# A change to a kernel

A Trainium2 kernel in Tile. Each change is traced through the code before it is run; then its result is given, and at the end why.

## The inputs

From the reference program:

~~~python
D_MODEL = 1024
BATCH = 1
SEQ = 1024
DEPTH = 1
DEC_BATCH = 8
DEC_SEQ = 8
PAST_LEN = 8192
PAGE_SIZE = 128
D_MIX = 2 * D_MODEL
HG_WIDTH = D_MIX // 2
HG_DK = 128
HG_DV = 128
HG_HEADS = HG_WIDTH // HG_DV
HG_CHUNK = 16
M_WIDTH = D_MIX - HG_WIDTH
M_HEADDIM = 64
M_HEADS = M_WIDTH // M_HEADDIM
M_DSTATE = 128
M_GROUPS = 2
M_CONV = 4
M_CHUNK = 128
M_CONV_DIM = M_WIDTH + 2 * M_GROUPS * M_DSTATE
D_FF = 4 * D_MODEL
NORM_EPS = 1e-5
SPLITS = (HG_HEADS * HG_DK, HG_HEADS * HG_DK, HG_WIDTH, HG_WIDTH, M_WIDTH, M_CONV_DIM, M_HEADS)
D_IN_PROJ = sum(SPLITS)
SPLIT_POINTS = tuple(sum(SPLITS[:i + 1]) for i in range(len(SPLITS) - 1))
kernel_name = 'hymba_hgrn2_ssd_decoder_step'
_drawn_inputs = setup_inputs
def setup_inputs(seed: int = 0) -> dict:
    key = jax.random.key(seed)
    ks = jax.random.split(key, 24)
    nrm = jax.random.normal
    dt0 = jnp.exp(jax.random.uniform(ks[10], (DEPTH, M_HEADS), minval=math.log(1e-3), maxval=math.log(1e-1)))
    return {
        'x_prompt': nrm(ks[0], (BATCH, SEQ, D_MODEL), jnp.float32),
        'x_sample': nrm(ks[1], (DEC_BATCH, DEC_SEQ, D_MODEL), jnp.float32),
        'state_hgrn': 0.5 * nrm(ks[2], (DEPTH, DEC_BATCH, HG_HEADS, HG_DK, HG_DV), jnp.float32),
        'state_ssm': 0.3 * nrm(ks[3], (DEPTH, DEC_BATCH, M_HEADS, M_HEADDIM, M_DSTATE), jnp.float32),
        'state_conv': nrm(ks[4], (DEPTH, DEC_BATCH, M_CONV - 1, M_CONV_DIM), jnp.float32),
        'hg_lb_logits': 0.1 * nrm(ks[5], (DEPTH + 1, HG_HEADS * HG_DK), jnp.float32),
        'ln1': 1.0 + 0.02 * nrm(ks[6], (DEPTH, D_MODEL), jnp.float32),
        'w_in': nrm(ks[7], (DEPTH, D_MODEL, D_IN_PROJ), jnp.float32) * D_MODEL ** -0.5,
        'hg_norm': 1.0 + 0.02 * nrm(ks[8], (DEPTH, HG_HEADS, HG_DV), jnp.float32),
        'conv_w': nrm(ks[9], (DEPTH, M_CONV, M_CONV_DIM), jnp.float32) * M_CONV ** -0.5,
        'conv_b': 0.02 * nrm(ks[11], (DEPTH, M_CONV_DIM), jnp.float32),
        'dt_bias': dt0 + jnp.log(-jnp.expm1(-dt0)),
        'a_log': jnp.log(jax.random.uniform(ks[12], (DEPTH, M_HEADS), minval=1.0, maxval=16.0)),
        'd_skip': 1.0 + 0.1 * nrm(ks[13], (DEPTH, M_HEADS), jnp.float32),
        'm_norm': 1.0 + 0.02 * nrm(ks[14], (DEPTH, M_WIDTH), jnp.float32),
        'w_out': nrm(ks[15], (DEPTH, D_MIX, D_MODEL), jnp.float32) * D_MIX ** -0.5,
        'ln2': 1.0 + 0.02 * nrm(ks[16], (DEPTH, D_MODEL), jnp.float32),
        'w_up': nrm(ks[17], (DEPTH, D_MODEL, D_FF), jnp.float32) * D_MODEL ** -0.5,
        'w_down': nrm(ks[18], (DEPTH, D_FF, D_MODEL), jnp.float32) * D_FF ** -0.5,
        'ln_f': 1.0 + 0.02 * nrm(ks[19], (D_MODEL,), jnp.float32),
    }
def setup_inputs(seed=0):
    import zlib
    import numpy as np
    out = dict(_drawn_inputs(seed))
    spreads = {}
    factors = {'hg_norm': 8.0, 'm_norm': 4.87, 'ln2': 3.599, 'ln_f': 2.845}
    for name, (base, spread) in spreads.items():
        noise = np.random.default_rng([zlib.crc32(name.encode()), seed]).standard_normal(out[name].shape)
        drawn = base * np.exp(spread * noise) if base else spread * noise
        out[name] = __import__('jax').numpy.asarray(drawn.astype(out[name].dtype))
    for name, factor in factors.items():
        out[name] = (out[name] * factor).astype(out[name].dtype)
    return out
~~~

## The kernel

This version passes the check below. Parts that the changes do not touch are left out, as marked.

~~~python
from contextlib import ExitStack
import concourse.bass as bass
import concourse.tile as tile
from concourse import mybir
F32 = mybir.dt.float32
F32R = mybir.dt.float32r
U32 = mybir.dt.uint32
AF = mybir.ActivationFunctionType
ALU = mybir.AluOpType
AX = mybir.AxisListType
PSUM = bass.MemoryType.PSUM
DRAM = bass.MemoryType.DRAM
P = 128
D = 1024
KO = D // P
SEQ = 1024
NB = 8
TS = 8
NS = NB * TS
T = SEQ + NS
NC = SEQ // P
NT = NC + 1
DFF = 4096
NH = 8
MH = 16
HD = 64
XBC = 1536
C_Q, C_F, C_I, C_G, C_Z, C_X, C_DT = 0, 1024, 2048, 3072, 4096, 5120, 6656
# ... lines 29 to 43 left out
def bc(ap, axis, n):
    a = ap.unsqueeze(axis)
    shape = list(a.shape)
    shape[axis] = n
    return a.broadcast_to(shape)
class Kernel:
# ... lines 50 to 52 left out
    def nm(self, s):
        self.uid += 1
        return f"{s}_{self.uid}"
# ... lines 56 to 61 left out
    def setup(self):
        nc, a = self.nc, self.a
        nc.scalar.preload_act_table_set("natural_log_exp_and_others")
        cst = self.cst = self.ctx.enter_context(self.tc.tile_pool(name="cst", bufs=1))
        self.dr = self.ctx.enter_context(self.tc.tile_pool(name="dr", bufs=1, space=DRAM))
        self.w = self.ctx.enter_context(self.tc.tile_pool(name="w", bufs=3))
        self.io = self.ctx.enter_context(self.tc.tile_pool(name="io", bufs=4))
        self.ps = self.ctx.enter_context(self.tc.tile_pool(name="ps", bufs=3, space=PSUM))
# ... lines 70 to 77 left out
        self.szd = dr.tile([T, D], F32, name="szd")
# ... lines 79 to 83 left out
        self.xtd = dr.tile([T, D], F32, name="xtd")
        self.bcd = dr.tile([4, P, T], F32, name="bcd")
        self.btd = dr.tile([2, T, P], F32, name="btd")
        self.cumd = dr.tile([P, P], F32, name="cumd")
# ... lines 88 to 96 left out
    def params(self):
        nc, a, cst = self.nc, self.a, self.cst
        if True:
            pp = cst
            rows = pp.tile([100, P], F32, name="prows")
# ... lines 102 to 133 left out
    def rstd(self, pool, ss, n, count, name):
        nc = self.nc
        rows = ss.shape[0]
        ms = pool.tile([rows, n], F32, name=self.nm(name + "m"), tag=name + "m")
        y = pool.tile([rows, n], F32, name=self.nm(name + "y"), tag=name + "y")
        t = pool.tile([rows, n], F32, name=self.nm(name + "t"), tag=name + "t")
        nc.vector.tensor_scalar(out=ms, in0=ss, scalar1=1.0 / count, scalar2=EPS, op0=ALU.mult, op1=ALU.add)
        nc.scalar.activation(y, ms, AF.Ln)
        nc.scalar.activation(y, y, AF.Exp, scale=-0.5)
# ... lines 143 to 147 left out
    def sigmoid_from_exp(self, t):
# ... lines 149 to 151 left out
        nc.scalar.activation(t, t, AF.Exp, scale=-1.0)
# ... lines 153 to 170 left out
    def split(self, hi, lo, x, engine=None):
        nc = self.nc
        nc.scalar.copy(hi, x)
        (engine or nc.vector).tensor_tensor(out=lo, in0=x, in1=hi.bitcast(F32), op=ALU.subtract)
    def mm3(self, ps, sh, sl, mh, ml, start, stop):
        nc = self.nc
        nc.tensor.matmul(ps, sh, mh, start=start, stop=False)
        nc.tensor.matmul(ps, sh, ml, start=False, stop=False)
        return nc.tensor.matmul(ps, sl, mh, start=False, stop=stop)
# ... lines 180 to 183 left out
    def stacked(self, pool, x, n, name):
# ... lines 185 to 187 left out
        nc.vector.tensor_tensor(out=out[NS:P], in0=x[NS:P], in1=out[NS:P].bitcast(F32), op=ALU.subtract)
        return out
    def per_sequence(self, pool, hi, lo, name, tag=None):
# ... lines 191 to 193 left out
        gp.tensor_tensor(out=oh, in0=bc(hi.bitcast(F32), 1, NB), in1=bc(self.seqm, 2, P), op=ALU.mult)
        gp.tensor_tensor(out=ol, in0=bc(lo[0:NS].bitcast(F32), 1, NB), in1=bc(self.seqm[0:NS], 2, P), op=ALU.mult)
# ... lines 196 to 204 left out
    def mm_stacked(self, ps, st, mh, ml):
        self.nc.tensor.matmul(ps, st, mh, start=True, stop=False)
        self.nc.tensor.matmul(ps, st[0:NS], ml, start=False, stop=True)
    def gemm_fm(self, wt, xh, xl, nk, evac, wcol=0, blocks=BLOCKS, tag="mm"):
        cols = slice(wcol, wcol + P)
        for n0, n in blocks:
            ps = self.ps.tile([P, 512], F32, name=self.nm("mm"), tag=tag, bufs=3)
            for k in range(nk):
                hi, lo = wt(k)
                self.mm3(ps[:, :n], hi[:, cols], lo[:, cols], xh(k, n0, n), xl(k, n0, n), k == 0, k == nk - 1)
            evac(ps, n0, n)
    def gemm_fm_k(self, wt, xh, xl, nk, evac, tag, blocks=BLOCKS):
        ps = [self.ps.tile([P, 512], F32, name=self.nm("mk"), tag=tag, bufs=3) for _ in blocks]
        for k in range(nk):
            hi, lo = wt(k)
# ... lines 220 to 227 left out
    def token_tile(self, s0, i):
        nc, a = self.nc, self.a
        rows = P if i < NC else NS
        R = slice(0, rows)
        sl = slice(i * P, i * P + rows)
# ... lines 233 to 235 left out
        nc.scalar.activation(sq[R], x[R], AF.Square, accum_out=ss[R])
        r = self.rstd(s0, ss[R], 1, D, f"r{rows}")
        rb = s0.tile([P, P], F32, name=self.nm("rb"), tag="rb", bufs=2)
        nc.vector.tensor_scalar(out=rb[R], in0=self.ones[R], scalar1=r, scalar2=None, op0=ALU.mult)
        xT = s0.tile([P, KO, P], F32, name=self.nm("xT"), tag="xT", bufs=2)
        for hf in range(2):
            pt = self.ps.tile([P, 4, P], F32, name=self.nm("tp"), tag="tp", bufs=2)
            for j in range(4):
                k = 4 * hf + j
                nc.tensor.transpose(pt[:, j, R], x[R, k * P:(k + 1) * P], self.ident[R, R])
            if hf == 0 or i > 1:
                nc.scalar.copy(xT[:, 4 * hf:4 * hf + 4, R], pt[:, :, R])
            else:
                nc.vector.tensor_copy(xT[:, 4 * hf:4 * hf + 4, R], pt[:, :, R])
        pb = self.ps.tile([P, 512], F32, name=self.nm("pb"), tag="sm", bufs=3)
        nc.tensor.matmul(pb[:, R], rb[R], self.ident[R, R], start=True, stop=True)
        h = s0.tile([P, KO, P], F32, name=self.nm("h"), tag="h", bufs=2)
        for k in range(KO):
            nc.vector.scalar_tensor_tensor(out=h[:, k, R], in0=xT[:, k, R], scalar=self.ln1[:, k:k + 1],
                                           in1=pb[:, R], op0=ALU.mult, op1=ALU.mult)
            nc.scalar.copy(self.hh[k][:, sl], h[:, k, R])
            nc.gpsimd.tensor_tensor(out=self.hl[k][:, sl], in0=h[:, k, R], in1=self.hh[k][:, sl].bitcast(F32),
                                    op=ALU.subtract)
            if i == NC:
                nc.scalar.copy(self.hh[k][:, T:], self.hl[k][:, sl].bitcast(F32))
        for c, s_ in self.places(i):
            nc.sync.dma_start(self.xTd[:, :, c].rearrange("k p t -> p k t"), xT[:, :, s_])
    def places(self, i):
        if i < NC:
            c = i // 4 * TH + i % 4 * P
            return [(slice(c, c + P), slice(0, P))]
        n = NS // 2
        return [(slice(h * TH + SEQ // 2, (h + 1) * TH), slice(h * n, (h + 1) * n)) for h in range(2)]
    def tm_weight(self, cols):
        nc, w = self.nc, self.w
        tot = sum(n for _, n in cols)
        parts = []
        for hf in range(2):
            raw = w.tile([P, 4, tot], F32, name=self.nm("wr"), tag="wr", bufs=2)
            o = 0
            for c0, n in cols:
                nc.sync.dma_start(raw[:, :, o:o + n], self.a["w_in"][0, hf * 512:(hf + 1) * 512, c0:c0 + n]
                                  .rearrange("(k p) c -> p k c", p=P))
# ... lines 279 to 285 stand in the diff
        for k in range(KO):
            hi, lo = wt(k)
            if i < NC:
                self.mm3(ps[:, :tot], self.hh[k][:, sl], self.hl[k][:, sl], hi, lo, k == 0, k == KO - 1)
            else:
# ... lines 291 to 302 stand in the diff
        if j == 0:
            self.token_tile(s0, 0)
        wt = wt or self.tm_weight([(C_I + v0, v1 - v0)])
        for i in range(NT):
            if j == 0 and i > 0:
# ... lines 308 to 333 stand in the diff
            xs = a["x_sample"].rearrange("b t d -> (b t) d")
            self.xin = []
            for i in range(NT):
                x = s0.tile([P, D], F32, name=self.nm("x"), tag="x", bufs=4)
                if i < NC:
# ... lines 339 to 342 left out
                if i == 0:
                    wt = self.tm_weight([(C_DT, MH), (C_I, 260 - MH)])
                    self.first_gain(s0)
                if i == 3:
                    dtb = s0.tile([P, MH], F32, name="dtb", bufs=1)
                    nc.sync.dma_start(dtb, a["dt_bias"][0].partition_broadcast(P))
                    nega = s0.tile([P, MH], F32, name="nega", bufs=1)
# ... lines 350 to 356 stand in the diff
        nc = self.nc
        crow = s0.tile([24, XBC], F32, name="crow", bufs=1)
        nc.sync.dma_start(crow, self.a["state_conv"][0].rearrange("b j c -> (b j) c"))
        pt = self.ps.tile([P, 12, 24], F32, name="phist", tag="tp", bufs=2)
        for f in range(12):
# ... lines 362 to 364 left out
    def dt_math(self, s0, nega):
        nc, cst = self.nc, self.cst
        dt = self.dtt
        m = s0.tile([P, NT, MH], F32, name="dtm", bufs=1)
        e = s0.tile([P, NT, MH], F32, name="dte", bufs=1)
        u = s0.tile([P, NT, MH], F32, name="dtu", bufs=1)
# ... lines 371 to 373 left out
        nc.scalar.activation(e, e, AF.Exp)
        nc.vector.tensor_scalar(out=u, in0=e, scalar1=1.0, scalar2=None, op0=ALU.add)
        nc.vector.tensor_tensor(out=m, in0=m, in1=e, op=ALU.add)
        l = s0.tile([P, NT, MH], F32, name="dtl", bufs=1)
        nc.scalar.activation(l, u, AF.Ln)
        nc.vector.tensor_scalar(out=u, in0=u, scalar1=-1.0, scalar2=None, op0=ALU.add)
        nc.vector.tensor_tensor(out=e, in0=e, in1=u, op=ALU.subtract)
# ... lines 381 to 383 left out
        nc.scalar.activation(nega, nega, AF.Exp)
        la = s0.tile([P, NT, MH], F32, name="la", bufs=1)
        nc.vector.tensor_tensor(out=la, in0=dt, in1=bc(nega, 1, NT), op=ALU.mult)
        nc.vector.tensor_scalar(out=la, in0=la, scalar1=-1.0, scalar2=None, op0=ALU.mult)
        self.tri = cst.tile([P, P], F32, name="tri")
        nc.gpsimd.affine_select(out=self.tri, in_=self.ones, pattern=[[1, P]], compare_op=ALU.is_ge,
                                fill=0.0, base=0, channel_multiplier=-1)
        self.sameb = cst.tile([NS, NB, TS], F32, name="sameb")
        ones3 = self.ones[0:NS, 0:NS].rearrange("p (b t) -> p b t", b=NB)
        nc.gpsimd.affine_select(out=self.sameb, in_=ones3, pattern=[[-TS, NB], [0, TS]],
                                compare_op=ALU.is_ge, fill=0.0, base=0, channel_multiplier=1)
        nc.gpsimd.affine_select(out=self.sameb, in_=self.sameb, pattern=[[TS, NB], [0, TS]],
                                compare_op=ALU.is_ge, fill=0.0, base=TS - 1, channel_multiplier=-1)
        self.trib = cst.tile([NS, NS], F32, name="trib")
        nc.gpsimd.tensor_tensor(out=self.trib, in0=self.sameb.rearrange("p b t -> p (b t)"),
                                in1=self.tri[0:NS, 0:NS], op=ALU.mult)
        sameb = self.sameb.rearrange("p b t -> p (b t)")
        pc = self.ps.tile([P, 512], F32, name="pcum", tag="sm", bufs=3)
        nc.tensor.matmul(pc[:, 0:P], self.tri, la[:, 0:NC, :].rearrange("p c h -> p (c h)"), start=True, stop=True)
        nc.tensor.matmul(pc[0:NS, P:P + MH], self.trib, la[0:NS, NC, :], start=True, stop=True)
        nc.tensor.matmul(pc[:, 256:256 + P], self.ones, la[:, 0:NC, :].rearrange("p c h -> p (c h)"),
                         start=True, stop=True)
        nc.tensor.matmul(pc[0:NS, 256 + P:256 + P + MH], sameb, la[0:NS, NC, :], start=True, stop=True)
        self.cum = cst.tile([P, NT, MH], F32, name="cum")
        self.te = cst.tile([P, NT, MH], F32, name="te")
        self.fs = cst.tile([P, NT, MH], F32, name="fs")
        self.cd = cst.tile([P, NC, MH], F32, name="cd")
        cum, te = self.cum, self.te
        nc.vector.tensor_copy(cum[:, 0:NC, :], pc[:, 0:P].rearrange("p (c h) -> p c h", h=MH))
        nc.vector.tensor_copy(cum[0:NS, NC, :], pc[0:NS, P:P + MH])
        nc.vector.tensor_tensor(out=te[:, 0:NC, :], in0=pc[:, 256:256 + P].rearrange("p (c h) -> p c h", h=MH),
                                in1=cum[:, 0:NC, :], op=ALU.subtract)
        nc.vector.tensor_tensor(out=te[0:NS, NC, :], in0=pc[0:NS, 256 + P:256 + P + MH], in1=cum[0:NS, NC, :],
                                op=ALU.subtract)
        nc.scalar.activation(self.cd, pc[:, 256:256 + P].rearrange("p (c h) -> p c h", h=MH), AF.Exp)
        for sl in ((slice(0, P), slice(0, NC)), (slice(0, NS), slice(NC, NT))):
            nc.scalar.activation(te[sl[0], sl[1], :], te[sl[0], sl[1], :], AF.Exp)
            nc.scalar.activation(self.fs[sl[0], sl[1], :], cum[sl[0], sl[1], :], AF.Exp)
        self.cds = cst.tile([P, MH // 2, NB], F32, name="cds")
# ... lines 423 to 427 left out
        nc.gpsimd.affine_select(out=sm2, in_=ones3, pattern=[[-NS, 2], [-TS, NB]],
                                compare_op=ALU.is_ge, fill=0.0, base=0, channel_multiplier=1)
        nc.gpsimd.affine_select(out=sm2, in_=sm2, pattern=[[NS, 2], [TS, NB]],
                                compare_op=ALU.is_ge, fill=0.0, base=TS - 1, channel_multiplier=-1)
        nc.gpsimd.tensor_tensor(out=self.seqm, in0=sm2[:, 0], in1=sm2[:, 1], op=ALU.add)
        lae = s0.tile([NS, MH, HD], F32, name="lae", bufs=1)
        nc.gpsimd.tensor_copy(lae, bc(la[0:NS, NC, :], 2, HD))
        pd = self.ps.tile([P, 512], F32, name="pcds", tag="sm", bufs=3)
        for hp in range(MH // 2):
            nc.tensor.matmul(pd[:, hp * NB:(hp + 1) * NB], lae[:, 2 * hp:2 * hp + 2, :].rearrange("p h d -> p (h d)"),
                             bm, start=True, stop=True)
        nc.scalar.activation(self.cds, pd[:, 0:MH // 2 * NB].rearrange("p (a b) -> p a b", b=NB), AF.Exp)
        pt = self.ps.tile([P, 512], F32, name="pcumT", tag="tp", bufs=2)
        nc.tensor.transpose(pt[:, 0:P], cum[:, 0:NC, :].rearrange("p c h -> p (c h)"), self.ident)
        nc.tensor.transpose(pt[0:MH, P:P + NS], cum[0:NS, NC, :], self.ident[0:NS, 0:NS])
        ct = s0.tile([P, P + NS], F32, name="cumT", bufs=1)
        nc.vector.tensor_copy(ct[:, 0:P], pt[:, 0:P])
        nc.vector.tensor_copy(ct[0:MH, P:P + NS], pt[0:MH, P:P + NS])
        nc.sync.dma_start(self.cumd, ct[:, 0:P])
        nc.sync.dma_start(self.cumsd, ct[0:MH, P:P + NS])
    def ssd(self):
        nc, a = self.nc, self.a
        with ExitStack() as es:
            g = self.g = es.enter_context(self.tc.tile_pool(name="sd", bufs=2, reuse_waits="tile"))
# ... lines 452 to 469 stand in the diff
                    nc.tensor.transpose(pt[0:27, j * P:(j + 1) * P], self.cs[:, 4 * q + j, :], self.ident)
                crow = self.c2("ms", [P, 512])
                nc.scalar.copy(crow[0:27, :], pt[0:27, :])
# ... lines 473 to 485 stand in the diff
    def em(self, name, shape):
        return self.g.tile(shape, F32, name=self.nm(name), tag="em", bufs=4)
    def conv_tile(self, f):
        nc, a, g = self.nc, self.a, self.g
        xh, xl = self.hslice()
        wt = self.weight(a["w_in"][0, :, C_X + f * P:C_X + (f + 1) * P], KO, P)
        prev = [None]
        def evac(p_, n0, n):
# ... lines 494 to 511 left out
            nc.scalar.activation(acc[:, 0:w], raw[:, 0:w], AF.Identity, scale=self.cw[:, 0, f:f + 1],
                                 bias=self.cb[:, f:f + 1])
# ... lines 514 to 517 left out
            nc.scalar.activation(e[:, 0:w], acc[:, 0:w], AF.Exp, scale=-1.0)
# ... lines 519 to 526 left out
            if f >= 8:
                nc.sync.dma_start(self.bcd[f - 8][:, n0:n0 + n], act[:, 0:n])
            if f < 10:
                dst = self.xtd[:, f * P:(f + 1) * P] if f < 8 else self.btd[f - 8]
# ... lines 531 to 534 left out
                    nc.tensor.transpose(pt[:, j, :], act[:, j * P:(j + 1) * P], self.ident)
                if q:
                    nc.tensor.transpose(pt[0:q, nch, :], act[:, m:n], self.ident)
                nc.scalar.copy(tok[:, 0:nch], pt[:, 0:nch])
                nc.sync.dma_start(dst[n0:n0 + m, :].rearrange("(c p) d -> p c d", p=P), tok[:, 0:nch])
                if q:
# ... lines 541 to 598 stand in the diff
        for j in range(4):
            nc.tensor.transpose(pt[:, j, :], st[:, j * P:(j + 1) * P], self.ident)
        so = self.c2("ms", [P, 4, P])
        nc.scalar.copy(so, pt)
        nc.sync.dma_start(a["o_smp"][0, 0, 8 * gi:8 * gi + 8].rearrange("(j h) p n -> (h p) j n", h=2), so)
    def ssd_x(self, x, rows, c, h0):
        nc = self.nc
# ... lines 606 to 618 stand in the diff
        nc.scalar.activation(y[r_], y[r_], AF.Copy, scale=r)
        pt = self.ps.tile([P, 4, P], F32, name=self.nm("pyt"), tag="tp", bufs=2)
        for j in range(4):
            nc.tensor.transpose(pt[:, j, 0:rows], y[r_, j * P:(j + 1) * P], self.ident[0:rows, 0:rows])
        ms = self.c2("ms", [P, 4, P])
        nc.vector.tensor_tensor(out=ms[:, :, 0:rows], in0=pt[:, :, 0:rows], in1=bc(self.mn[:, 4 * gi:4 * gi + 4], 2, rows),
                                op=ALU.mult)
        for c, s_ in self.places(col // P):
            nc.sync.dma_start(self.mixd[KO + 4 * gi:KO + 4 * gi + 4, :, c].rearrange("k p t -> p k t"), ms[:, :, s_])
    def ssd_sample(self, gi):
        nc, a, g, ps = self.nc, self.a, self.g, self.ps
        h0 = gi * 8
        R = slice(0, NS)
        bt = g.tile([P, 2, NS], F32, name=self.nm("bcs"), tag="bcs", bufs=1)
        nc.sync.dma_start(bt[:, 0, :], self.bcd[gi][:, SEQ:T])
        nc.sync.dma_start(bt[:, 1, :], self.bcd[2 + gi][:, SEQ:T])
        btok = g.tile([P, P], F32, name=self.nm("bts"), tag="bts", bufs=1)
        for r in (0, NS):
            nc.sync.dma_start(btok[r:r + NS], self.btd[gi][SEQ:T, :])
        bth, btl = self.hilo(g, btok, P, "bt")
        bmh, bml = self.per_sequence(g, bth, btl, "bm", "em")
        pc = ps.tile([P, 512], F32, name=self.nm("pcbs"), tag="sm", bufs=3)
        nc.tensor.matmul(pc[R, 0:NS], bt[:, 0, :], bt[:, 1, :], start=True, stop=True)
        cbs = g.tile([NS, NS], F32, name=self.nm("cbs"), tag="cbs")
        nc.vector.tensor_tensor(out=cbs, in0=pc[R, 0:NS], in1=self.trib, op=ALU.mult)
        em = self.em("ems", [P, 8, P])
        ev = em[R, :, 0:NS]
        nc.sync.dma_start(ev, self.cumsd[h0:h0 + 8, :].partition_broadcast(NS))
        sz = self.c2("sz", [P, 512])
# ... lines 648 to 658 stand in the diff
        nc.vector.tensor_tensor(out=x[R], in0=py[R], in1=x[R], op=ALU.add)
        nc.sync.dma_start(te[NS:P], te[R])
        ted = self.stacked(g, te.rearrange("p h d -> p (h d)"), 512, "ted")
        cts = self.beside(g, bt[:, 1, :], "cts", "bts")
        yf = self.c2("ms", [P, 4, P])
        nc.gpsimd.memset(yf, 0.0)
        for j in range(4):
            hh = h0 + 2 * j
            s0 = self.em("ss0", [P, NB, P])
            nc.sync.dma_start(s0, a["state_ssm"][0, :, hh:hh + 2].rearrange("b h p n -> (h p) b n"))
            for hf in range(2):
                pt = ps.tile([P, 4, P], F32, name=self.nm("pst"), tag="tp", bufs=2)
                for q in range(4):
                    nc.tensor.transpose(pt[:, q, :], s0[:, 4 * hf + q, :], self.ident)
                sth, stl = (g.tile([P, 4, P], F32R, name=self.nm("stb"), tag=t, bufs=2) for t in ("ct", "btok"))
                self.split(sth, stl, pt)
                pi = ps.tile([P, 4, P], F32, name=self.nm("pis"), tag="sm", bufs=3)
                nc.tensor.matmul(pi, cts, sth, start=True, stop=False)
                nc.tensor.matmul(pi, cts, stl, start=False, stop=True)
                self.own_sequence(yf[:, j, :], pi, 4 * hf)
            nc.gpsimd.tensor_tensor(out=s0, in0=s0, in1=bc(self.cds[:, hh // 2, :], 2, P), op=ALU.mult)
            for hf in range(2):
                pd = ps.tile([P, 4, P], F32, name=self.nm("pds"), tag="sm", bufs=3)
                self.mm_stacked(pd, ted[:, j * P:(j + 1) * P], bmh[:, 4 * hf:4 * hf + 4, :],
                                bml[:, 4 * hf:4 * hf + 4, :])
# ... lines 684 to 689 stand in the diff
        nc.vector.tensor_tensor(out=yi[R], in0=yv[R], in1=yi[R], op=ALU.add)
        nc.vector.tensor_tensor(out=yi[R], in0=yi[R], in1=bc(self.fs[R, NC, h0:h0 + 8], 2, HD), op=ALU.mult)
        nc.gpsimd.tensor_tensor(out=x[R], in0=x[R], in1=yi[R], op=ALU.add)
        self.ssd_out(gi, x.rearrange("p h d -> p (h d)"), sz, NS, SEQ)
    def hslice(self):
        return (lambda k, n0, n: self.hh[k][:, n0:n0 + n]), (lambda k, n0, n: self.hl[k][:, n0:n0 + n])
    def hgrn(self, hs):
        nc, a = self.nc, self.a
        with ExitStack() as es:
# ... lines 699 to 705 left out
            nc.gpsimd.affine_select(out=m3, in_=self.tri.rearrange("p (b t) -> p b t", b=4),
                                    pattern=[[32, 4], [0, 32]], compare_op=ALU.is_ge, fill=0.0, base=31,
                                    channel_multiplier=-1)
            nc.gpsimd.affine_select(out=m3, in_=m3, pattern=[[-32, 4], [0, 32]], compare_op=ALU.is_ge, fill=0.0,
# ... lines 710 to 737 left out
    def hgrn_head(self, h):
        nc, a, g, ps = self.nc, self.a, self.g, self.ps
# ... lines 740 to 748 left out
        s0 = g.tile([P, NB, P], F32, name=self.nm("s0"), tag="s0")
        nc.sync.dma_start(s0, a["state_hgrn"][0, :, h].rearrange("b k v -> k b v"))
        A = wk("sig")
        wt = self.weight(a["w_in"][0, :, C_F + h * P:C_F + (h + 1) * P], KO, P)
        self.gemm_fm(wt, xh, xl, KO,
                     lambda p_, n0, n: nc.scalar.activation(A[:, n0:n0 + n], p_[:, :n], AF.Exp, scale=-1.0))
# ... lines 755 to 760 stand in the diff
        C = wk("cum")
        C32 = C[:, 0:SEQ].rearrange("p (b t) -> p b t", t=32)
        C8 = C[:, SEQ:T].rearrange("p (b t) -> p b t", t=TS)
        for n0, n in ((0, 512), (512, 512 + NS)):
            nc.vector.tensor_tensor_scan(out=C[:, n0:n0 + n], data0=self.scanm[:, 0:n], data1=LF[:, n0:n0 + n],
                                         initial=0.0, op0=ALU.mult, op1=ALU.add)
        fac = self.facs[h % 2]
        tot = C[:, 0:SEQ].rearrange("p (c b t) -> p c b t", b=4, t=32)[:, :, :, 31]
# ... lines 769 to 771 left out
        gp.tensor_copy(fr[:, :, 9:12:2], tot[:, :, 1:3])
        gp.tensor_copy(fr[:, :, 2], tot[:, :, 3])
        gp.tensor_tensor(out=fr[:, :, 1], in0=tot[:, :, 2], in1=tot[:, :, 3], op=ALU.add)
        gp.tensor_tensor(out=fr[:, :, 0], in0=tot[:, :, 1], in1=fr[:, :, 1], op=ALU.add)
        gp.tensor_copy(fr[:, :, 5], tot[:, :, 0])
        gp.tensor_tensor(out=fr[:, :, 6], in0=tot[:, :, 0], in1=tot[:, :, 1], op=ALU.add)
        gp.tensor_tensor(out=fr[:, :, 7], in0=fr[:, :, 6], in1=tot[:, :, 2], op=ALU.add)
        gp.tensor_tensor(out=fr[:, :, 8], in0=fr[:, :, 7], in1=tot[:, :, 3], op=ALU.add)
        nc.scalar.activation(fac, fr, AF.Exp)
        decs = g.tile([P, NB], F32, name=self.nm("decs"), tag="decs")
        nc.scalar.activation(decs, C8[:, :, TS - 1], AF.Exp)
        E1 = wk("e1")
        nc.vector.tensor_tensor(out=E1[:, 0:SEQ].rearrange("p (b t) -> p b t", t=32),
                                in0=bc(C32[:, :, 31], 2, 32), in1=C32, op=ALU.subtract)
        nc.vector.tensor_tensor(out=E1[:, SEQ:T].rearrange("p (b t) -> p b t", t=TS),
                                in0=bc(C8[:, :, TS - 1], 2, TS), in1=C8, op=ALU.subtract)
        nc.scalar.activation(E1, E1, AF.Exp)
        KEB = E1
        nc.vector.tensor_tensor(out=KEB, in0=K, in1=E1, op=ALU.mult)
        ke2 = g.tile([P, 2, NS], F32, name=self.nm("ke2"), tag="ke2", bufs=1)
        nc.gpsimd.tensor_copy(ke2, bc(KEB[:, SEQ:T], 1, 2))
        KE = wk("ke")
        nc.vector.tensor_tensor(out=KE[:, 0:SEQ].rearrange("p (c b t) -> p c b t", b=4, t=32),
                                in0=KEB[:, 0:SEQ].rearrange("p (c b t) -> p c b t", b=4, t=32),
                                in1=bc(fac[:, :, 0:4], 3, 32), op=ALU.mult)
# ... lines 797 to 802 stand in the diff
        nc.gpsimd.tensor_copy(Dm[:, SEQ:T], C[:, SEQ:T])
        Q = wk("q")
        wt = self.weight(a["w_in"][0, :, C_Q + h * P:C_Q + (h + 1) * P], KO, P)
        self.gemm_fm(wt, xh, xl, KO, lambda p_, n0, n: nc.scalar.copy(Q[:, n0:n0 + n], p_[:, :n]))
        KD = wk("kd")
        nc.scalar.activation(KD, Dm, AF.Exp, scale=-1.0)
        nc.vector.tensor_tensor(out=KD, in0=K, in1=KD, op=ALU.mult)
        nc.scalar.activation(Dm, Dm, AF.Exp)
        EQ = wk("eq")
        nc.scalar.activation(EQ, C, AF.Exp)
# ... lines 813 to 815 left out
        nc.gpsimd.tensor_tensor(out=QI[:, 0:SEQ].rearrange("p (c b t) -> p c b t", b=4, t=32),
                                in0=EQ[:, 0:SEQ].rearrange("p (c b t) -> p c b t", b=4, t=32),
                                in1=bc(fac[:, :, 4:8], 3, 32), op=ALU.mult)
        Q128 = g.tile([P, NC, 2, 32], F32, name=self.nm("q128"), tag="q128", bufs=1)
        nc.vector.tensor_tensor(out=Q128, in0=EQ[:, 0:SEQ].rearrange("p (c b t) -> p c b t", b=4, t=32)[:, :, 2:4],
                                in1=bc(fac[:, :, 10:12], 3, 32), op=ALU.mult)
# ... lines 822 to 828 left out
        wt = self.weight(a["w_in"][0, :, C_G + h * P:C_G + (h + 1) * P], KO, P)
        if h < NH - 1:
            self.gemm_fm(wt, xh, xl, KO, lambda p_, n0, n: nc.scalar.copy(G[:, n0:n0 + n], p_[:, :n]))
        else:
            self.gemm_fm_k(wt, xh, xl, KO, lambda p_, n0, n: nc.scalar.copy(G[:, n0:n0 + n], p_[:, :n]), "mm")
        SG = wk("sg")
        nc.scalar.activation(SG, G, AF.Exp, scale=-1.0)
        self.sigmoid_from_exp(SG)
        nc.vector.tensor_tensor(out=SG, in0=G, in1=SG, op=ALU.mult)
        pa = ps.tile([P, 512], F32, name=self.nm("pas"), tag="sm", bufs=3)
# ... lines 839 to 844 left out
        pd = ps.tile([P, 4, P], F32, name=self.nm("pds"), tag="sm", bufs=3)
        for j, c in enumerate(cs):
            nc.tensor.matmul(pd[:, j, :], KET0[:, j, :], vt[:, c, :], start=True, stop=True)
        for j, c in enumerate(cs):
            if c == 0:
                nc.vector.tensor_copy(S[:, 0, :], pd[:, 0, :])
            else:
                nc.vector.scalar_tensor_tensor(out=S[:, c, :], in0=S[:, c - 1, :], scalar=fac[:, c, 8:9],
                                               in1=pd[:, j, :], op0=ALU.mult, op1=ALU.add)
# ... lines 854 to 860 left out
        pa = ps.tile([P, 4, P], F32, name=self.nm("pa"), tag="sm", bufs=3)
# ... lines 862 to 864 left out
        pl = ps.tile([P, 2, 4, 64], F32, name=self.nm("pl"), tag="sm", bufs=3)
# ... lines 866 to 874 left out
        nc.vector.copy_predicated(at0, bc(self.m32.bitcast(U32), 1, 4), pa)
# ... lines 876 to 879 left out
        po = ps.tile([P, 4, P], F32, name=self.nm("po"), tag="sm", bufs=3)
# ... lines 881 to 890 left out
        pd = ps.tile([P, 4, P], F32, name=self.nm("pds"), tag="sm", bufs=3)
        for j, c in enumerate(cs):
            nc.tensor.matmul(pd[:, j, :], KET1[:, j, :], vt[:, c, :], start=True, stop=True)
        for j, c in enumerate(cs):
            if c == 0:
                nc.vector.tensor_copy(S[:, 0, :], pd[:, 0, :])
            else:
                nc.vector.scalar_tensor_tensor(out=S[:, c, :], in0=S[:, c - 1, :], scalar=fac[:, c, 8:9],
                                               in1=pd[:, j, :], op0=ALU.mult, op1=ALU.add)
        cs = range(4, 8)
        pa = ps.tile([P, 4, P], F32, name=self.nm("pa"), tag="sm", bufs=3)
# ... lines 902 to 904 left out
        pl = ps.tile([P, 2, 4, 64], F32, name=self.nm("pl"), tag="sm", bufs=3)
# ... lines 906 to 914 left out
        nc.vector.copy_predicated(at1, bc(self.m32.bitcast(U32), 1, 4), pa)
# ... lines 916 to 919 left out
        po = ps.tile([P, 4, P], F32, name=self.nm("po"), tag="sm", bufs=3)
# ... lines 921 to 937 left out
        for hf in range(2):
            sh = g.tile([P, T], F32R, name=self.nm("sh"), tag="wk", bufs=10)[:, 0:D].rearrange("p (b v) -> p b v", v=P)
            self.split(sh[:, 0:4], sh[:, 4:8], s0[:, 4 * hf:4 * hf + 4], nc.gpsimd)
            po = ps.tile([P, 4, P], F32, name=self.nm("posf"), tag="sm", bufs=3)
# ... lines 942 to 950 left out
        for hf in range(2):
            pd = ps.tile([P, 4, P], F32, name=self.nm("pdss"), tag="sm", bufs=3)
# ... lines 953 to 975 left out
    def outproj(self):
        nc, a, ps = self.nc, self.a, self.ps
# ... lines 978 to 984 left out
        for half in (1, 0):
            for t in (0, 1):
                mix = self.mix.pop((half, t))
                for i, d in enumerate((0, 4, 1, 5, 2, 6, 3, 7)):
                    wt = self.weight(a["w_out"][0, half * D:(half + 1) * D, d * P:(d + 1) * P], KO, P)
# ... lines 990 to 995 left out
                        rs[n0] = self.io.tile([P, 384], F32, name=self.nm("res"), tag="res")
# ... lines 997 to 1054 left out
        nc, ps = self.nc, self.ps
# ... lines 1056 to 1110 left out
        for _ in range((0, 0, 0, 2, 2, 1, 1)[i]):
# ... lines 1112 to 1155 left out
        for _ in range(2):
# ... lines 1157 to 1281 left out
        for hf in range(2):
# ... lines 1283 to 1286 left out
    def final_tile(self, acc, us, side, wts, lnf, i):
        nc, a, ps, fin = self.nc, self.a, self.ps, self.fin
        rows = P if i < NC else NS
        R_ = slice(0, rows)
        half, sl = i // 4, slice(i % 4 * P, i % 4 * P + P)
# ... lines 1292 to 1294 left out
        for hf in range(2):
# ... lines 1296 to 1327 left out
        for hf in range(2):
# ... lines 1329 to 1367 left out
~~~

## The check

Each version is built for the chip and then run in the instruction-level simulator with its race detector on. The run must end, and the outputs must be finite and agree with the reference within bounds. A version can fail by a data race, a semaphore race, a deadlock, NaN or inf, wrong values, a read of memory that it has not written, or a refusal by the build. The simulator fills memory that was never written with NaN and refuses most reads of bytes that still belong to an earlier tile. Tile gives a tile its slot at its first write; tiles of one tag take their slots in the order in which the code first writes them, while other ready work may be reordered; a deadlock over slots is found when the kernel is built. The race detector takes semaphore waits and drains, with what follows from them, as order. Queue order serves between TensorE's matmuls and transposes, except in the row-tile case below; on another engine it does not order a compute instruction's write after an earlier compute instruction's read, whatever the distance. It also counts as data races, when nothing orders them, two engines on one PSUM bank and 32-partition quadrant, reads included; two matmuls from different row tiles of one tiling mode into one bank and quadrant; and two Pool instructions in which different Q7 cores both read or both write the same 16 partitions, the cores being counted from each operand's start partition. A wait on an engine's compute instruction covers its earlier compute instructions. Most reads of SBUF or PSUM bytes last written under another tensor's name are refused, padding included.

## Change 1, to the kernel above

~~~diff
--- before.py
+++ after.py
@@ -279,7 +279,9 @@
                 o += n
             parts.append(self.units(raw, 4, tot, 2))
         return lambda k: parts[k // 4](k % 4)
-    def tm_gemm(self, wt, i, tot, pool):
+    def stage(self):
+        return self.io.tile([P, 384], F32, name=self.nm("st"), tag="res")
+    def tm_gemm(self, wt, i, tot):
         nc = self.nc
         ps = self.ps.tile([P, 512], F32, name=self.nm("mm"), tag="mm", bufs=3)
         sl = slice(i * P, (i + 1) * P)
@@ -291,12 +293,12 @@
                 nc.tensor.matmul(ps[:, :tot], self.hh[k][:, sl], hi, start=k == 0, stop=False)
                 nc.tensor.matmul(ps[:, :tot], self.hh[k][:, sl], lo, start=False, stop=k == KO - 1)
         if i == NC:
-            t = pool.tile([P, 260], F32, name=self.nm("st"), tag="st", bufs=3)[0:NS, :tot]
+            t = self.stage()[0:NS, :tot]
             nc.vector.tensor_copy(t, ps[NS:P, :tot])
             nc.vector.tensor_tensor(out=t, in0=ps[0:NS, :tot], in1=t, op=ALU.add)
             return t
         return ps
-    def v_chunk(self, pool, j, s0=None, dtb=None, wt=None):
+    def v_chunk(self, j, s0=None, dtb=None, wt=None):
         nc = self.nc
         o = MH if j == 0 else 0
         v0, v1 = 260 * j - MH + o, 260 * (j + 1) - MH
@@ -308,26 +310,35 @@
                 self.token_tile(s0, i)
             if j == 0 and i == 3:
                 self.params()
-            ps = self.tm_gemm(wt, i, 260, pool)
+            ps = self.tm_gemm(wt, i, 260)
             rows = P if i < NC else NS
-            st = pool.tile([P, 260], F32, name=self.nm("st"), tag="st", bufs=3)
+            st = self.stage()
             nc.scalar.copy(st[0:rows, o:260], ps[0:rows, o:260])
             nc.sync.dma_start(self.vd[i * P:i * P + rows, v0:v1], st[0:rows, o:260])
             if j == 0:
                 nc.vector.tensor_tensor(out=self.dtt[0:rows, i, :], in0=ps[0:rows, 0:MH], in1=dtb[0:rows],
                                         op=ALU.add)
-    def z_chunk(self, pool, j):
+            yield
+    def fill(self, n):
+        while n and self.filler:
+            try:
+                next(self.filler[0])
+                n -= 1
+            except StopIteration:
+                self.filler.pop(0)
+    def z_chunk(self, j):
         nc = self.nc
         wt = self.tm_weight([(C_Z + 256 * j, 256)])
         for i in range(NT):
-            ps = self.tm_gemm(wt, i, 256, pool)
+            ps = self.tm_gemm(wt, i, 256)
             rows = P if i < NC else NS
             R = slice(0, rows)
-            st = pool.tile([P, 260], F32, name=self.nm("sz"), tag="st", bufs=3)
+            st = self.stage()
             nc.scalar.activation(st[R, 0:256], ps[R, 0:256], AF.Exp, scale=-1.0)
             self.sigmoid_from_exp(st[R, 0:256])
             nc.vector.tensor_tensor(out=st[R, 0:256], in0=ps[R, 0:256], in1=st[R, 0:256], op=ALU.mult)
             nc.sync.dma_start(self.szd[i * P:i * P + rows, 256 * j:256 * (j + 1)], st[R, 0:256])
+            yield
     def stage01(self):
         nc, a, cst = self.nc, self.a, self.cst
         with self.tc.tile_pool(name="s0", bufs=2) as s0:
@@ -350,7 +361,8 @@
                     nc.sync.dma_start(nega, a["a_log"][0].partition_broadcast(P))
             self.dtt = cst.tile([P, NT, MH], F32, name="dtt")
             nc.gpsimd.memset(self.dtt[:, NC, :], 0.0)
-            self.v_chunk(s0, 0, s0, dtb, wt)
+            for _ in self.v_chunk(0, s0, dtb, wt):
+                pass
             self.dt_math(s0, nega)
             self.conv_history(s0)
     def conv_history(self, s0):
@@ -452,18 +464,18 @@
             self.dsk = g.tile([P, MH], F32, name="dsk", bufs=1)
             nc.sync.dma_start(self.dsk, a["d_skip"][0].partition_broadcast(P))
             self.cs = g.tile([P, 12, 27], F32, name="cs", bufs=1)
+            self.filler = []
             for f in (10, 8, 0, 1, 2, 3):
                 self.conv_tile(f)
-            self.z_chunk(g, 0)
-            self.z_chunk(g, 1)
-            st = self.ssd_half(0, 0, None)
-            st = self.ssd_half(0, 1, st)
-            self.ssd_sample(0)
-            self.z_chunk(g, 2)
-            self.z_chunk(g, 3)
-            self.ssd_final(0, st)
+            for j in range(2):
+                for _ in self.z_chunk(j):
+                    pass
+            self.filler = [self.z_chunk(2), self.z_chunk(3)]
+            self.ssd_group(0)
+            self.fill(18)
             for f in (11, 9, 4, 5, 6, 7):
                 self.conv_tile(f)
+            self.filler = [self.v_chunk(1), self.v_chunk(2)]
             for q in range(3):
                 pt = self.ps.tile([P, 512], F32, name=self.nm("pcs"), tag="tp", bufs=2)
                 for j in range(4):
@@ -473,13 +485,10 @@
                 cols = slice(q * 512, (q + 1) * 512)
                 nc.sync.dma_start(a["o_cvp"][0, 0, :, cols], crow[0:3, :])
                 nc.sync.dma_start(a["o_cvs"][0, :, :, cols].rearrange("b j c -> (b j) c"), crow[3:27, :])
-            self.ssd_sample(1)
-            st = self.ssd_half(1, 0, None)
-            st = self.ssd_half(1, 1, st)
-            self.ssd_final(1, st)
-            self.v_chunk(g, 1)
-            self.v_chunk(g, 2)
-            self.v_chunk(g, 3)
+                self.fill(1)
+            self.ssd_group(1)
+            self.fill(18)
+            self.filler = [self.v_chunk(3)]
     C2 = {"sz": 3, "x": 3, "xdt": 3, "te": 2, "st": 3, "ms": 2}
     def c2(self, name, shape):
         return self.g.tile(shape, F32, name=self.nm(name), tag="c2" + name, bufs=self.C2[name])
@@ -541,58 +550,90 @@
                     nc.scalar.copy(tok[0:q, nch], pt[0:q, nch])
                     nc.sync.dma_start(dst[SEQ:T, :], tok[0:q, nch, :])
         self.gemm_fm(wt, xh, xl, KO, evac)
-    def ssd_half(self, gi, hf, st):
+    def ssd_group(self, gi):
+        self.ch = {}
+        st = None
+        self.ssd_pre(gi, 0)
+        self.ssd_mid(gi, 0)
+        for c in range(NC):
+            if c + 1 < NC:
+                self.ssd_pre(gi, c + 1)
+            self.fill(1)
+            st = self.ssd_prod(gi, c, st)
+            if c + 1 < NC:
+                self.ssd_mid(gi, c + 1)
+            self.fill(1)
+            if c:
+                self.ssd_end(gi, c - 1)
+            if c == 3:
+                self.ssd_sample(gi)
+        self.ssd_final(gi, st)
+        self.ssd_end(gi, NC - 1)
+    def ssd_pre(self, gi, c):
         nc, a, g, ps = self.nc, self.a, self.g, self.ps
-        h0 = gi * 8
-        sl = slice(hf * 512, (hf + 1) * 512)
-        bt, ct, btok, cbm = (g.tile([P, 4, P], F32, name=self.nm(t), tag=t, bufs=b)
-                             for t, b in (("bt", 1), ("ct", 2), ("btok", 2), ("cbm", 1)))
-        nc.sync.dma_start(bt, self.bcd[gi][:, sl].rearrange("p (c t) -> p c t", c=4))
-        nc.sync.dma_start(ct, self.bcd[2 + gi][:, sl].rearrange("p (c t) -> p c t", c=4))
-        nc.sync.dma_start(btok, self.btd[gi][sl, :].rearrange("(c p) n -> p c n", p=P))
-        pc = ps.tile([P, 4, P], F32, name=self.nm("pcb"), tag="sm", bufs=3)
-        for j in range(4):
-            nc.tensor.matmul(pc[:, j, :], bt[:, j, :], ct[:, j, :], start=True, stop=True)
-        nc.vector.tensor_tensor(out=cbm, in0=pc, in1=bc(self.tri, 1, 4), op=ALU.mult)
-        for j in range(4):
-            c = 4 * hf + j
-            rows = slice(c * P, (c + 1) * P)
-            em = self.em("em", [P, 8, P])
-            nc.sync.dma_start(em, self.cumd[c * MH + h0:c * MH + h0 + 8, :].partition_broadcast(P))
-            sz = self.c2("sz", [P, 512])
-            nc.sync.dma_start(sz, self.szd[rows, gi * 512:(gi + 1) * 512])
-            x = self.c2("x", [P, 8, HD])
-            nc.sync.dma_start(x.rearrange("p h d -> p (h d)"), self.xtd[rows, gi * 512:(gi + 1) * 512])
-            nc.gpsimd.tensor_tensor(out=em, in0=em, in1=bc(self.cum[:, c, h0:h0 + 8], 2, P), op=ALU.subtract)
-            nc.vector.tensor_scalar(out=em, in0=em, scalar1=0.0, scalar2=None, op0=ALU.min)
-            nc.scalar.activation(em, em, AF.Exp)
-            nc.vector.tensor_tensor(out=em, in0=em, in1=bc(cbm[:, j, :], 1, 8), op=ALU.mult)
-            xdt, te = self.ssd_x(x, P, c, h0)
-            pi = None
-            if c > 0:
-                pi = ps.tile([P, 512], F32, name=self.nm("pyi"), tag="sm", bufs=3)
-                nc.tensor.matmul(pi, ct[:, j, :], st, start=True, stop=True)
-            pd = ps.tile([P, 512], F32, name=self.nm("pdd"), tag="sm", bufs=3)
-            nc.tensor.matmul(pd, btok[:, j, :], te.rearrange("p h d -> p (h d)"), start=True, stop=True)
-            stn = self.c2("st", [P, 512])
-            if c > 0:
-                nc.gpsimd.tensor_tensor(out=stn.rearrange("p (h d) -> p h d", d=HD),
-                                        in0=st.rearrange("p (h d) -> p h d", d=HD),
-                                        in1=bc(self.cd[:, c, h0:h0 + 8], 2, HD), op=ALU.mult)
-                nc.vector.tensor_tensor(out=stn, in0=pd, in1=stn, op=ALU.add)
-            else:
-                nc.vector.tensor_copy(stn, pd)
-            py = ps.tile([P, 8, HD], F32, name=self.nm("py"), tag="sm", bufs=3)
-            for h in range(8):
-                nc.tensor.matmul(py[:, h, :], em[:, h, :], xdt[:, h, :], start=True, stop=True)
-            nc.vector.tensor_tensor(out=x, in0=py, in1=x, op=ALU.add)
-            if c > 0:
-                nc.vector.tensor_tensor(out=xdt, in0=pi.rearrange("p (h d) -> p h d", d=HD),
-                                        in1=bc(self.fs[:, c, h0:h0 + 8], 2, HD), op=ALU.mult)
-                nc.gpsimd.tensor_tensor(out=x, in0=x, in1=xdt, op=ALU.add)
-            st = stn
-            self.ssd_out(gi, x.rearrange("p h d -> p (h d)"), sz, P, c * P)
-        return st
+        h0, j = gi * 8, c % 4
+        if j == 0:
+            sl = slice(c * P, c * P + 512)
+            bt, ct, btok, cbm = (g.tile([P, 4, P], F32, name=self.nm(t), tag=t, bufs=b)
+                                 for t, b in (("bt", 1), ("ct", 2), ("btok", 2), ("cbm", 1)))
+            nc.sync.dma_start(bt, self.bcd[gi][:, sl].rearrange("p (c t) -> p c t", c=4))
+            nc.sync.dma_start(ct, self.bcd[2 + gi][:, sl].rearrange("p (c t) -> p c t", c=4))
+            nc.sync.dma_start(btok, self.btd[gi][sl, :].rearrange("(c p) n -> p c n", p=P))
+            pc = ps.tile([P, 4, P], F32, name=self.nm("pcb"), tag="sm", bufs=3)
+            for q in range(4):
+                nc.tensor.matmul(pc[:, q, :], bt[:, q, :], ct[:, q, :], start=True, stop=True)
+            nc.vector.tensor_tensor(out=cbm, in0=pc, in1=bc(self.tri, 1, 4), op=ALU.mult)
+            self.bc4 = ct, btok, cbm
+        rows = slice(c * P, (c + 1) * P)
+        em = self.em("em", [P, 8, P])
+        nc.sync.dma_start(em, self.cumd[c * MH + h0:c * MH + h0 + 8, :].partition_broadcast(P))
+        x = self.c2("x", [P, 8, HD])
+        nc.sync.dma_start(x.rearrange("p h d -> p (h d)"), self.xtd[rows, gi * 512:(gi + 1) * 512])
+        sz = self.c2("sz", [P, 512])
+        nc.sync.dma_start(sz, self.szd[rows, gi * 512:(gi + 1) * 512])
+        self.ch[c] = [em, x, sz, *self.bc4]
+    def decay(self, em, cbm, rows, c, h0):
+        nc = self.nc
+        for h in range(8):
+            nc.vector.tensor_scalar(out=em[:, h, :], in0=em[:, h, :], scalar1=self.cum[0:rows, c, h0 + h:h0 + h + 1],
+                                    scalar2=0.0, op0=ALU.subtract, op1=ALU.min)
+        nc.scalar.activation(em, em, AF.Exp)
+        nc.vector.tensor_tensor(out=em, in0=em, in1=bc(cbm, 1, 8), op=ALU.mult)
+    def ssd_mid(self, gi, c):
+        em, x, sz, ct, btok, cbm = self.ch[c]
+        self.ch[c] += self.ssd_x(x, P, c, gi * 8)
+        self.decay(em, cbm[:, c % 4, :], P, c, gi * 8)
+    def ssd_prod(self, gi, c, st):
+        nc, ps = self.nc, self.ps
+        h0, j = gi * 8, c % 4
+        em, x, sz, ct, btok, cbm, xdt, te = self.ch[c]
+        pi = None
+        if c > 0:
+            pi = ps.tile([P, 512], F32, name=self.nm("pyi"), tag="sm", bufs=3)
+            nc.tensor.matmul(pi, ct[:, j, :], st, start=True, stop=True)
+        pd = ps.tile([P, 512], F32, name=self.nm("pdd"), tag="sm", bufs=3)
+        nc.tensor.matmul(pd, btok[:, j, :], te.rearrange("p h d -> p (h d)"), start=True, stop=True)
+        stn = self.c2("st", [P, 512])
+        if c > 0:
+            nc.vector.tensor_tensor(out=stn.rearrange("p (h d) -> p h d", d=HD),
+                                    in0=st.rearrange("p (h d) -> p h d", d=HD),
+                                    in1=bc(self.cd[:, c, h0:h0 + 8], 2, HD), op=ALU.mult)
+            nc.vector.tensor_tensor(out=stn, in0=pd, in1=stn, op=ALU.add)
+        else:
+            nc.vector.tensor_copy(stn, pd)
+        py = ps.tile([P, 8, HD], F32, name=self.nm("py"), tag="sm", bufs=3)
+        for h in range(8):
+            nc.tensor.matmul(py[:, h, :], em[:, h, :], xdt[:, h, :], start=True, stop=True)
+        if c > 0:
+            nc.vector.tensor_tensor(out=te, in0=pi.rearrange("p (h d) -> p h d", d=HD),
+                                    in1=bc(self.fs[:, c, h0:h0 + 8], 2, HD), op=ALU.mult)
+        nc.vector.tensor_tensor(out=x, in0=py, in1=x, op=ALU.add)
+        if c > 0:
+            nc.vector.tensor_tensor(out=x, in0=x, in1=te, op=ALU.add)
+        return stn
+    def ssd_end(self, gi, c):
+        em, x, sz = self.ch.pop(c)[:3]
+        self.ssd_out(gi, x.rearrange("p h d -> p (h d)"), sz, P, c * P)
     def ssd_final(self, gi, st):
         nc, a = self.nc, self.a
         pt = self.ps.tile([P, 4, P], F32, name=self.nm("pst"), tag="tp", bufs=2)
@@ -606,13 +647,13 @@
         xdt, te = self.c2("xdt", [P, 8, HD]), self.c2("te", [P, 8, HD])
         r = slice(0, rows)
         nc.vector.tensor_tensor(out=xdt[r], in0=x[r], in1=bc(self.dtt[r, c, h0:h0 + 8], 2, HD), op=ALU.mult)
-        nc.gpsimd.tensor_tensor(out=te[r], in0=xdt[r], in1=bc(self.te[r, c, h0:h0 + 8], 2, HD), op=ALU.mult)
+        nc.vector.tensor_tensor(out=te[r], in0=xdt[r], in1=bc(self.te[r, c, h0:h0 + 8], 2, HD), op=ALU.mult)
         nc.vector.tensor_tensor(out=x[r], in0=x[r], in1=bc(self.dsk[r, h0:h0 + 8], 2, HD), op=ALU.mult)
         return xdt, te
     def ssd_out(self, gi, y, sz, rows, col):
         nc, g = self.nc, self.g
         r_ = slice(0, rows)
-        nc.gpsimd.tensor_tensor(out=y[r_], in0=y[r_], in1=sz[r_], op=ALU.mult)
+        nc.vector.tensor_tensor(out=y[r_], in0=y[r_], in1=sz[r_], op=ALU.mult)
         ss = g.tile([P, 1], F32, name=self.nm("yss"), tag="yss")
         nc.scalar.activation(sz[r_], y[r_], AF.Square, accum_out=ss[r_])
         r = self.rstd(g, ss[r_], 1, 512, f"yr{rows}")
@@ -648,11 +689,9 @@
         nc.sync.dma_start(sz[R], self.szd[SEQ:T, gi * 512:(gi + 1) * 512])
         x = self.c2("x", [P, 8, HD])
         nc.sync.dma_start(x[R].rearrange("p h d -> p (h d)"), self.xtd[SEQ:T, gi * 512:(gi + 1) * 512])
-        nc.gpsimd.tensor_tensor(out=ev, in0=ev, in1=bc(self.cum[R, NC, h0:h0 + 8], 2, NS), op=ALU.subtract)
-        nc.vector.tensor_scalar(out=ev, in0=ev, scalar1=0.0, scalar2=None, op0=ALU.min)
-        nc.scalar.activation(ev, ev, AF.Exp)
-        nc.vector.tensor_tensor(out=ev, in0=ev, in1=bc(cbs, 1, 8), op=ALU.mult)
+        self.decay(ev, cbs, NS, NC, h0)
         xdt, te = self.ssd_x(x, NS, NC, h0)
+        self.fill(1)
         py = ps.tile([P, 8, HD], F32, name=self.nm("pys"), tag="sm", bufs=3)
         for h in range(8):
             nc.tensor.matmul(py[R, h, :], ev[:, h, :], xdt[R, h, :], start=True, stop=True)
@@ -684,6 +723,7 @@
                 nc.vector.tensor_tensor(out=s0[:, 4 * hf:4 * hf + 4, :], in0=pd, in1=s0[:, 4 * hf:4 * hf + 4, :],
                                         op=ALU.add)
             nc.sync.dma_start(a["o_sms"][0, :, hh:hh + 2].rearrange("b h p n -> (h p) b n"), s0)
+            self.fill(1)
         yv = yf.rearrange("p j (h d) -> p (j h) d", d=HD)
         yi = self.c2("xdt", [P, 8, HD])
         nc.vector.tensor_copy(yi[R], yv[NS:P])
@@ -755,6 +795,7 @@
         self.sigmoid_from_exp(A)
         LF = wk("lf")
         nc.scalar.activation(LF, A, AF.Ln, bias=self.lb[:, h:h + 1], scale=self.oml[:, h:h + 1])
+        self.fill(4)
         K = A
         nc.vector.tensor_scalar(out=K, in0=A, scalar1=self.noml[:, h:h + 1], scalar2=self.oml[:, h:h + 1],
                                 op0=ALU.mult, op1=ALU.add)
@@ -797,6 +838,7 @@
         K128 = g.tile([P, NC, 2, 32], F32, name=self.nm("k128"), tag="k128", bufs=1)
         nc.vector.tensor_tensor(out=K128, in0=KEB[:, 0:SEQ].rearrange("p (c b t) -> p c b t", b=4, t=32)[:, :, 0:2],
                                 in1=bc(fac[:, :, 9:11], 3, 32), op=ALU.mult)
+        self.fill(9)
         Dm = wk("dm")
         nc.vector.tensor_tensor(out=Dm[:, 0:SEQ].rearrange("p (b t) -> p b t", t=32),
                                 in0=C32, in1=bc(C32[:, :, 15], 2, 32), op=ALU.subtract)
~~~

### Trace

1. Hunks in order.
- `stage`, `tm_gemm`, `v_chunk`, `z_chunk`: staging tiles move from tag "st" ([P,260], bufs 3) to `self.io` tag "res" ([P,384], pool bufs 4). Both chunk functions become generators, and `fill(n)` advances them.
- `stage01` drains `v_chunk(0)`.
- `ssd`: the filler lists are set; `v_chunk(3)` is left for `hgrn`.
- `ssd_half` becomes pre/mid/prod/end, and `ssd_sample` moves to `c == 3`. Tags touched: bt 1, ct 2, btok 2, cbm 1, em 4, c2x 3, c2sz 3, c2xdt 3, c2te 2, c2st 3, c2ms 2, PSUM sm 3, tp 2, mm 3.
- `decay` is new; `te` becomes the scratch in place of `xdt`; several GpSimd ops move to VectorE.
- `ssd_sample` gains `fill(1)` five times; `hgrn_head` gains `fill(4)` and `fill(9)`.

2. Do the fillers write `szd` before it is read? Group 0 reads columns 0:512, written by `z_chunk(0)` and `z_chunk(1)`, both drained beforehand. Group 1 reads 512:1024 from chunks 2 and 3, which need 9+9 = 18 yields. Group 0 offers 16+5 = 21 fills and `self.fill(18)` follows, so all are traced before `ssd_group(1)`.

3. Is `vd` complete before `hgrn` reads it? `v_chunk(1)` and `v_chunk(2)` need 18 yields and get 3+21+18. `v_chunk(3)` covers columns 764:1024, and head 0 traces all nine tiles (4, then 5 of the 9). Head h owns columns 128h:128h+128, so 764 is first reached by head 5 (640:768). The `vd` load is left out. For head 0 the columns come from `v_chunk(0)` (0:244), written long before.

4. Staging tag "res", 4 slots. At `i == NC` two tiles are live, `t` and `st`; both are consumed inside the same yield. The widths 260 and 256 fit in 384, and every read is of `[R, o:260]` or `[R, 0:256]`, just written. The pool `io` already holds `self.io.tile([P, 384], ... tag="res")`, so SBUF does not grow and tag "st" goes away. This point raises nothing.

5. Do filler weights block a live weight? A generator's `wt` stays live across yields. Inside `ssd_group` no `self.weight` call is printed, and the z fillers end before `conv_tile(11)`. In `hgrn_head(0)`, `v_chunk(3)` starts at `fill(4)` after the F GEMM and ends at `fill(9)` before `wt = self.weight(... C_Q ...)`. No printed weight allocation falls in that window. `weight` and `units` are left out.

6. Slot count of x, sz, xdt, te up to the sample. The trace order is pre0, mid0; c=0: pre1, prod0, mid1; c=1: pre2, prod1, mid2, end0; c=2: pre3, prod2, mid3, end1; c=3: pre4, prod3, mid4, end2, sample.
- x0..x2 fill 3 slots. x3 (pre3) needs end0, traced earlier. x4 needs end1, also earlier. The same holds for sz.
- At the sample, x3 and x4 are live (end3 comes at c=4) and x2 is freed by end2, so the sample's x is the third. sz likewise.
- x5 (pre5, c=4) needs the sample's slot or x3's; the sample is earlier.
- te, 2 slots: te3 is released by `x = x + te` in prod3; te4 lives until prod4; the sample's te is the second.
- xdt, 3 slots: xdt4, the sample's xdt and `yi` make three.
All four tags fit exactly.

7. Tag em, 4 slots. em3 is freed by prod3, and em4 is live until prod4. The sample takes `bmh, bml = self.per_sequence(g, bth, btl, "bm", "em")`, two tiles whose allocation lines are left out, then `ems`: at most four with em4. `s0 = self.em("ss0", ...)` at worst needs the slot of `ems`, whose last read is the `py` matmuls, traced earlier. Each later `s0` at worst follows the store of the previous one. If both tiles from `per_sequence` are under tag em, this serialises and still completes.

8. Tags ct and btok, 2 slots each. The sample allocates `sth, stl = (g.tile(..., tag=t, bufs=2) for t in ("ct", "btok"))`. The first block's `ct` is last read in prod3 by `matmul(pi, ct[:, j, :], st)`, and its `btok` by the `pd` matmul; both precede the sample. The second block's pair (pre4) holds one slot each until prod7. So `sth` and `stl` have one slot each; each pair is last read by the two `pi` matmuls and freed. Eight uses run in series, none depending on prod4. No cycle forms.

9. Tags bt and cbm, 1 slot each. The second `cbm` write in pre4 needs the first `cbm` released. Its last read is `decay(em, cbm[:, 3, :])` in mid3, traced at c=2, earlier. mid3 needs em3 and x3, both available by step 6. The second `bt` is released by the `pc` matmuls in pre4. The sample's `bt` uses tag "bcs" and its `btok` uses "bts". `self.hilo(g, btok, P, "bt")` has its tag lines left out; were it "bt", that slot is free after pre4.

10. Tags st, ms and PSUM sm. st: `st` and `stn` are live, two of three. In the sample, `yf` holds one ms slot until `yi` is formed; its `ssd_out` takes the other. `ssd_final` then end7 use ms in turn. In prod, `pi`, `pd`, `py` are three sm tiles, each read within prod. end's `pt` uses tp and fillers use mm. Each PSUM tile has one VectorE reader with a single PSUM input, as the Trainium skill's page "PSUM — Partial Sum Buffer" requires.

11. Values in `decay`. Before: em − cum broadcast, min 0, exp, times cbm. Now per head `(em - cum[:, c, h0+h]) min 0.0` with a [rows,1] fp32 pointer scalar and an immediate. For c=7, gi=1, h=7 the scalar is `cum[0:128, 7, 15:16]`, written by `tensor_copy(cum[:, 0:NC, :], ...)`. For the sample, `cum[0:64, 8, ...]` is written by `tensor_copy(cum[0:NS, NC, :], ...)`. `ev[:, h, :]` is [64,64] from partition 0, the same start as the scalar. The arithmetic equals the old one.

12. The `te` scratch. `te` is overwritten by `pi * fs` after the `pd` matmul has read it; Tile tracks that write-after-read on the tile across TensorE and VectorE. The shape is [P,8,64], matching `pi` rearranged. x becomes py + x·dsk + pi·fs as before. At c=0 both `te` lines are skipped. `self.ch[c] += self.ssd_x(...)` extends six items to eight, matching the unpacking in prod. `self.bc4` is captured per chunk, so chunk 3 keeps the first block and chunk 4 takes the second.

13. Moved engines. The `stn`, `te` and `y*sz` ops have both SBUF inputs at partition 0, which is legal for VectorE per the Trainium skill's page "VectorE: DVE Perf Modes". Removing them from GpSimd deletes no hand-written wait. `self.filler = []` is set before any `fill` call. `v_chunk(3)` run after the `sd` pool closes touches only `w`, `ps`, `io`, `hh` and `vd`.

14. Weighing. No printed line gives a fault. The riskiest place is the sample placed at `c == 3`, where x, sz, te, xdt and em are full and ct and btok have one spare slot. It is closed by `self.ssd_end(gi, c - 1)` standing before `self.ssd_sample(gi)`, and by prod3 releasing the first ct and btok. A slot deadlock through the tags of unprinted helpers is the remaining risk. The version is expected to pass.

Verdict before the run: it passes the check (chance of passing: 75 in 100).

### Result

The version passed the check. It also gave the right result on a Trainium2 chip.

## Why change 1 passed

A near version produced NaN or inf:

~~~text
NonfiniteError: dt.float32@em_351_2601_set+256:[[1024, 128], [1, 128]]_acted has 2080 nonfinite elements, 12.6953125%
~~~

From that version to this one:

~~~diff
--- before.py
+++ after.py
@@ -456,7 +456,4 @@
         nc.vector.tensor_copy(ct[:, 0:P], pt[:, 0:P])
         nc.vector.tensor_copy(ct[0:MH, P:P + NS], pt[0:MH, P:P + NS])
-        self.ncum = cum
-        nc.vector.tensor_scalar(out=cum[:, 0:NC, :], in0=cum[:, 0:NC, :], scalar1=-1.0, scalar2=None, op0=ALU.mult)
-        nc.vector.tensor_scalar(out=cum[0:NS, NC, :], in0=cum[0:NS, NC, :], scalar1=-1.0, scalar2=None, op0=ALU.mult)
         nc.sync.dma_start(self.cumd, ct[:, 0:P])
         nc.sync.dma_start(self.cumsd, ct[0:MH, P:P + NS])
@@ -599,6 +596,8 @@
         nc = self.nc
         for h in range(8):
-            nc.scalar.activation(em[:, h, :], em[:, h, :], AF.Exp, bias=self.ncum[0:rows, c, h0 + h:h0 + h + 1])
-        nc.vector.scalar_tensor_tensor(out=em, in0=em, scalar=1.0, in1=bc(cbm, 1, 8), op0=ALU.min, op1=ALU.mult)
+            nc.vector.tensor_scalar(out=em[:, h, :], in0=em[:, h, :], scalar1=self.cum[0:rows, c, h0 + h:h0 + h + 1],
+                                    scalar2=0.0, op0=ALU.subtract, op1=ALU.min)
+        nc.scalar.activation(em, em, AF.Exp)
+        nc.vector.tensor_tensor(out=em, in0=em, in1=bc(cbm, 1, 8), op=ALU.mult)
     def ssd_mid(self, gi, c):
         em, x, sz, ct, btok, cbm = self.ch[c]
~~~

The change holds because `decay` keeps the clamp ahead of the exponential. `em[s, h, t]` becomes cum[t] − cum[s], and cum falls along the chunk since `la` is negative. The value is therefore positive where t < s, the triangle that `self.tri` masks out through `cbm`. The line `tensor_scalar(..., scalar2=0.0, op0=ALU.subtract, op1=ALU.min)` caps the exponent at 0, so `activation(em, em, AF.Exp)` never exceeds 1. The kernel before the change had the same protection in `scalar1=0.0, scalar2=None, op0=ALU.min` before its Exp.

The near version negated `cum` in place under the name `self.ncum`, folded it into `AF.Exp, bias=self.ncum[...]`, and clamped afterwards with `scalar=1.0, in1=bc(cbm, 1, 8), op0=ALU.min`. The unclamped exponent overflowed fp32. The message names an `em` tile, pattern `[[1024, 128], [1, 128]]`: one head's 128×128 slice, likely h = 2 at offset 256. It counts 2080 of 16384 elements, 12.695%. That equals 64·65/2, the size of a corner triangle of side 64; the message gives no positions, but these are likely the pairs farthest apart in the masked half.

The deciding rule comes from the message: a non-finite result of an activation stops the run even where a later instruction would mask it. The Trainium skill's page "ScalarE: Activation LUTs" agrees that exp overflows for far positive inputs. On a chip the later min would likely turn inf into 1 before the zero mask; not run.

The trace in hindsight. Step 11 decided it: it traced `min 0.0` before exp, without naming the overflow this prevents. Step 14 ranked slot pressure first instead.

Step 10 is false in "Each PSUM tile has one VectorE reader": the filler `ps` of `z_chunk` is read by `nc.scalar.activation` as well as `nc.vector.tensor_tensor`, that of `v_chunk(1)` by `nc.scalar.copy` alone, and at `i == NC` `tm_gemm` reads it with two VectorE instructions. Step 4 is false in "every read is of `[R, o:260]` or `[R, 0:256]`": at `i == NC` in `v_chunk(0)` the tile `t` is also read over columns 0:260 by the add in `tm_gemm` and over 0:16 by the `self.dtt` add, all of it written before. Step 13 is false in "touches only `w`, `ps`, `io`, `hh` and `vd`": `v_chunk(3)` also reads `self.hl[k]` through `mm3` and `w_in` through `tm_weight`.

Steps 3, 5, 7 and 9 rested on left-out lines: the `vd` load, `weight`, `units`, `per_sequence`, `hilo`. The pass settles the doubt about a slot deadlock through those tags.

To carry over. When a change re-fuses a masked decay exp(cum[t] − cum[s]), check that the min with 0 still comes before the Exp. The masked triangle holds positive exponents that can overflow fp32, and a clamp placed after the Exp leaves inf in the intermediate tile.
